# A change to a kernel

A Trainium2 kernel in raw Bass. Each change is traced through the code before it is run; then its result is given, and at the end why.

## The inputs

From the reference program:

~~~python
D_MODEL = 1024
BATCH = 1
SEQ = 256
DEPTH = 2
CHUNK = 64
Q_BLOCK = 128
N_A_LAYERS = (DEPTH + 1) // 2
N_B_LAYERS = DEPTH - N_A_LAYERS
A_HEADS = 16
A_HEAD_DIM = D_MODEL // A_HEADS
B_HEADS = 16
NOPE_DIM = 64
ROPE_DIM = 32
V_DIM = 64
Q_RANK = 768
KV_RANK = 256
ROPE_THETA = 10000.0
N_EXPERTS = 16
N_GROUPS = 4
EXPERTS_PER_GROUP = N_EXPERTS // N_GROUPS
GROUP_SCORE_TOP = 2
TOP_K = 2
D_EXPERT = 512
EPS = 1e-6
DEPTH_2 = 4
N_MIXERS = 3
N_RET = (DEPTH_2 + 2) // 3
N_MOBA = (DEPTH_2 + 1) // 3
N_DIFF = DEPTH_2 // 3
RET_HEADS = 4
RET_DK = D_MODEL // RET_HEADS
RET_DV = 2 * RET_DK
RET_CHUNK = 128
ROPE_BASE = 10000.0
ATTN_HEADS = 16
HEAD_DIM = D_MODEL // ATTN_HEADS
MOBA_BLOCK = 256
MOBA_TOPK = 3
MOBA_Q_CHUNK = 16
DIFF_HEADS = ATTN_HEADS // 2
DIFF_V_DIM = 2 * HEAD_DIM
ATTN_Q_BLOCK = 128
REL_BUCKETS = 32
REL_MAX_EXACT = REL_BUCKETS // 2
REL_MAX_DISTANCE = 1024
D_FF = 4 * D_MODEL
NEG = -1e30
_drawn_inputs = setup_inputs
def setup_inputs(seed=0):
    out = dict(first_inputs(seed))
    for name, value in second_inputs(seed + 1).items():
        if name != "x":
            out[name + "_2"] = value
    return out
def setup_inputs(seed=0):
    import zlib
    import numpy as np
    out = dict(_drawn_inputs(seed))
    spreads = {}
    factors = {'b_norm_g': 8.0,
     'b_q_norm_g': 8.0,
     'moba_q_norm_2': 8.0,
     'moba_k_norm_2': 8.0,
     'diff_q_norm_2': 8.0,
     'diff_k_norm_2': 8.0,
     'diff_subln_2': 22.395}
    for name, (base, spread) in spreads.items():
        noise = np.random.default_rng([zlib.crc32(name.encode()), seed]).standard_normal(out[name].shape)
        drawn = base * np.exp(spread * noise) if base else spread * noise
        out[name] = __import__('jax').numpy.asarray(drawn.astype(out[name].dtype))
    for name, factor in factors.items():
        out[name] = (out[name] * factor).astype(out[name].dtype)
    return out
~~~

## The kernel

This version passes the check below. Parts that the changes do not touch are left out, as marked.

~~~python
from contextlib import ExitStack
import numpy as np
import concourse.bass as bass
from concourse import mybir
F32 = mybir.dt.float32
F32R = mybir.dt.float32r
I32 = mybir.dt.int32
ALU = mybir.AluOpType
ACT = mybir.ActivationFunctionType
X = mybir.AxisListType.X
P = 128
S = 256
TB = S // P
D = 1024
KD = D // P
HEADS = 16
HD = D // HEADS
NOPE, ROPE = 64, 32
# ... lines 19 to 21 left out
EXPERTS, GROUPS = 16, 4
PER_GROUP = EXPERTS // GROUPS
# ... lines 24 to 29 left out
NEG = -1e30
RAW = 6
# ... lines 32 to 38 stand in the diff
MODS = 28
STAGES = {"a": range(4, 8), "out_a": range(8, 10), "moe0": range(10, 20),
# ... lines 41 to 43 left out
    return next(name for name, ms in STAGES.items() if m in ms)
# ... lines 45 to 51 left out
def shape_constants():
# ... lines 53 to 67 left out
    half = ROPE // 2
# ... lines 69 to 82 left out
        "slots": np.tile(np.arange((LIGHT + 2) * WIN, dtype=f)[None, :], (P, 1)),
# ... lines 84 to 96 left out
    def take(self, what, k=1):
        at = self.n.get(what, 0)
        self.n[what] = at + k
        return at
# ... lines 101 to 117 left out
def norm_plan(p, after, late=False):
    n = Phase()
    n.after, n.late = after, late
# ... lines 121 to 126 left out
    n.by_block = late
# ... lines 128 to 137 left out
    a.gate = None
# ... lines 139 to 143 left out
        a.gate = p.fills(1)[0]
# ... lines 145 to 147 left out
    a.update = p.take("update")
    return a
def experts_plan(p, layer, nth, order, router):
    m = Phase()
    m.nth, m.order = nth, order
    m.norm = Phase()
    m.norm.after = m.norm.turned_after = p.n["update"]
# ... lines 155 to 159 left out
    m.unit_use = [Use(p.take("use")) for _ in range(UNITS)]
# ... lines 161 to 167 stand in the diff
    filled = [0, 0]
# ... lines 169 to 175 stand in the diff
        if at:
# ... lines 177 to 195 stand in the diff
def mlp_plan(p, layer):
# ... lines 197 to 199 left out
    m.first, m.ready = p.take("gated", FF_PARTS), p.take("ready", FF_PARTS)
    m.first_up = p.take("wide", FF_PARTS - WIDE_FROM) - WIDE_FROM
    m.up, m.up_too, m.down = [], [], []
# ... lines 203 to 210 left out
    m.update = p.take("update")
# ... lines 212 to 228 left out
    r.update = p.take("update")
# ... lines 230 to 259 left out
    for at, (first, last) in zip(range(LIGHT * PER_GROUP, EXPERTS), ((0, 4), (4, 9), (9, 14), (14, 20))):
        p.moe0.halves[at] = halves[first:last]
    for at, k in zip((13, 14, 15), (3, 2, 2)):
# ... lines 263 to 266 left out
    lt.after = p.n["update"]
# ... lines 268 to 299 left out
def spread(ap, axis, n):
    shape = list(ap.shape)
    return ap.unsqueeze(axis).to_broadcast(shape[:axis] + [n] + shape[axis:])
def build(nc, w, table, out, rel_scratch):
    plan = make_plan()
    ctx = ExitStack()
    with ctx:
        def sb(name, shape, dt=F32):
            return ctx.enter_context(nc.sbuf_tensor(name, shape, dt))
        def sem(name):
            return ctx.enter_context(nc.semaphore(name))
# ... lines 311 to 315 left out
        hT = sb("hT", [P, 2, KD, S], F32R)
# ... lines 317 to 351 left out
        rope = sb("rope", [P, 2, TB, ROPE // 2])
# ... lines 353 to 364 stand in the diff
        ones_col = squares[:, 2 * P - 1:2 * P]
        causal, chunked = masks[:, 0:S], masks[:, S:2 * S]
        inv_rope = small[:, 0:ROPE // 2]
        descending, ascending, after_it = (small[:, ROPE // 2 + GROUPS * i:ROPE // 2 + GROUPS * (i + 1)] for i in range(3))
# ... lines 369 to 409 left out
        for name, at, k in (("moe0", 16896, 4), ("moe1", 12288, 2)):
# ... lines 411 to 413 left out
        SLOTS = LIGHT * WIN
# ... lines 415 to 418 left out
        sel = rounded[:, 12288:13568].rearrange("p (b t) -> p b t", b=TB)
# ... lines 420 to 433 stand in the diff
        r_g = work[:, 8192:12288].rearrange("p (b n) -> p b n", b=TB)
# ... lines 435 to 450 left out
        MOD = {0: 0, "kv": 48, 1: 64}
        SH1, SC1, G1, SH2, SC2, G2 = (k * KD for k in range(6))
        pairs = [ctx.enter_context(nc.psum_tensor(f"pair{i}", [P, 1024], F32)) for i in range(2)]
        Y = ctx.enter_context(nc.psum_tensor("Y", [P, 2048], F32))
# ... lines 455 to 467 left out
        high_ready = sem("high_ready")
        low_ready = sem("low_ready")
        piece_done = sem("piece_done")
# ... lines 471 to 492 left out
        gate_filled = sem("gate_filled")
        gate_taken = sem("gate_taken")
        y_added = sem("y_added")
# ... lines 496 to 511 left out
        here_ready = sem("here_ready")
# ... lines 513 to 518 stand in the diff
        tmp_made = sem("tmp_made")
# ... lines 520 to 526 stand in the diff
        mods_taken = sem("mods_taken")
# ... lines 528 to 563 left out
        def wait_piece(eng, s):
            eng.wait_ge(piece_done, s + 1)
# ... lines 566 to 591 left out
        def unit_gate(m, v):
            return pair(m.unit_use[v])[:, 0:512]
# ... lines 594 to 600 left out
        def y_half(w):
            return Y[:, (w % 2) * D:(w % 2 + 1) * D]
        def y_parts(w):
            if w < LIGHT:
                return y_light[0][w], y_light[1][w]
            return tuple(part[w - LIGHT].rearrange("p k t -> p (k t)") for part in y_heavy)
        def wait_taken(eng, m, w):
            eng.wait_ge(y_taken, max(count for _, wn, count in m.takes if wn == w))
        def wait_halves(eng, count):
            if count:
                eng.wait_ge(y_taken, count)
# ... lines 612 to 619 left out
        def row_blocks(name, r0, c0, at=None):
# ... lines 621 to 659 left out
        def _(sp):
            def source(what):
                kind = what[0]
                if kind in ("cols", "tok"):
                    _, name, at, j = what
                    m = w[name]
                    return m[at].rearrange("(k p) n -> p k n", p=P)[:, :, j * 512:(j + 1) * 512]
                if kind == "rows":
                    _, (name, at), j = what
# ... lines 669 to 675 stand in the diff
                    return w["kv_w_up"].rearrange("(k p) n -> p k n", p=P)
# ... lines 677 to 680 left out
            def load(c, src, halves=(0, 1)):
                k = src.shape[1]
                for h in halves:
# ... lines 684 to 695 left out
                    for q, (to, src_part) in enumerate(quarters):
                        sp.dma_start(to, src_part).then_inc(raw_loaded[s % RAW][q], 16)
# ... lines 698 to 711 stand in the diff
            sp.wait_ge(first_loaded[5], 16)
            load_range(0, 1)
            load(1, source(plan.streamed[1]), (0,))
            wait_mod(sp, 0, 4)
            for dst, src in needed_later:
                sp.dma_start(dst, src, allow_slow_non_contiguous=True).then_inc(later_loaded, 16)
            sp.wait_ge(first_loaded[2 * FIRST_MODS - 1], 16)
# ... lines 719 to 729 left out
        def _(pool):
# ... lines 731 to 794 left out
        def _(pe):
# ... lines 796 to 1039 left out
            def gate_rows(outs, at):
                for i, out in enumerate(outs):
                    for k in range(out.shape[1] // P):
                        j = at + i * (out.shape[1] // P) + k
                        last = nc.tensor.matmul(out[:, k * P:(k + 1) * P], mod[:, j:j + 1].to_broadcast([P, P]), ident,
                                                start=True, stop=True)
                return last
# ... lines 1047 to 1144 left out
            def place_tokens(m):
                use = m.ranks
                ones_m = ones_col.to_broadcast([P, P])
                here = [route[:, 4, 24 + GROUPS * b:24 + GROUPS * (b + 1)] for b in range(TB)]
                wait_free(pe, use)
                pe.wait_ge(here_ready, m.nth + 1)
                counts, first, second = (pair(use)[:, GROUPS * i:GROUPS * (i + 1)] for i in range(3))
# ... lines 1152 to 1156 left out
            def gather_tokens(m):
# ... lines 1158 to 1169 left out
                pe.wait_ge(xn_low_made, m.nth + 1)
                for j in range(2):
                    light(j, xn_low, False).then_inc(fill_done, 1)
                for j in range(2, KD // 2):
# ... lines 1174 to 1179 stand in the diff
                        nc.tensor.matmul(ps, xn_high[:, b, ks], sel[:, b, SLOTS:], start=(b == 0), stop=False)
                        last = nc.tensor.matmul(ps, xn_low[:, b, ks], sel[:, b, SLOTS:],
                                                start=False, stop=(b == TB - 1))
                last.then_inc(heavy_gathered, 1)
                use = m.places
                wait_free(pe, use)
                pe.wait_ge(share_ready, m.nth + 1)
# ... lines 1187 to 1195 left out
            def experts(m):
                turn_x(m.norm)
                route_product(m)
                keep_busy(8)
# ... lines 1200 to 1205 stand in the diff
                    for q in range(2):
# ... lines 1207 to 1228 left out
                def turn(units):
                    for v, _ in units:
                        pe.wait_ge(product_ready, m.first + v + 1)
                        for f in range(4):
                            last = nc.tensor.transpose(unit_up(m, v)[:, f * P:(f + 1) * P],
                                                       unit_prod[:, v % 2, f * P:(f + 1) * P], ident)
# ... lines 1235 to 1246 stand in the diff
                                wait_emptied(pe, m.unit_use[v])
                            for n in range(2):
# ... lines 1249 to 1255 stand in the diff
                        for v, w in units:
                            for n in range(2):
# ... lines 1258 to 1266 stand in the diff
                    pe.wait_ge(act_ready, m.acts + v + 1)
# ... lines 1268 to 1277 left out
                    return last
# ... lines 1279 to 1285 stand in the diff
                    if at == 0:
                        pe.wait_ge(win_ready, 6 * m.nth + 2)
                    if heavy:
                        pe.wait_ge(win_ready, 6 * m.nth + 6)
# ... lines 1290 to 1292 left out
                    if at == 0:
                        pe.wait_ge(win_ready, 6 * m.nth + 4)
                    into_hidden(m.gate[at], unit_gate, units, 1)
                    if heavy:
                        down(at - 1)
                        if at in m.evals:
                            modulate(at)
# ... lines 1300 to 1305 stand in the diff
                    if at and not heavy:
                        if at == 1:
                            pe.wait_ge(tmp_made, 2 * m.nth + 2)
                        down(at - 1)
                pe.wait_ge(act_ready, m.acts + UNITS)
# ... lines 1311 to 1317 stand in the diff
                for b in range(TB):
# ... lines 1319 to 1324 stand in the diff
            def mlp(m):
# ... lines 1326 to 1536 left out
        def _(se):
            links, fed = [0], [0]
            def link(ins):
                links[0] += 1
                ins.then_inc(achain, 1)
                se.wait_ge(achain, links[0])
# ... lines 1543 to 1663 left out
            def experts(m, layer):
# ... lines 1665 to 1675 left out
                def modulated_copy(dst, src, k):
                    at = MOD[layer] + SH2 + k
                    return nc.scalar.activation(dst, src, ACT.Identity, bias=mod[:, at:at + 1], scale=gain[:, k:k + 1])
                for j, use in enumerate(m.gather):
                    wait_full(se, use)
                    if j >= 2:
                        se.wait_ge(win_ready, 6 * m.nth + j - 1)
                    for i in range(2):
                        last = modulated_copy(win_tmp[:, j % 2, i, :], pair(use)[:, 512 * i:512 * i + SLOTS], 2 * j + i)
# ... lines 1685 to 1696 stand in the diff
                        nc.scalar.activation(gated_high[:, v % 2, :, 0:WIN], unit_up(m, v).rearrange("p (f t) -> p f t", f=4),
                                             ACT.Copy).then_inc(gated_high_made, 1)
                def gate_acts(units, piece):
                    wait_piece(se, piece)
# ... lines 1701 to 1726 stand in the diff
                        feed(2 * m.down[at - 1] + 5)
                        y_highs(at - 1)
                    feed(u + 5)
                    if at and not heavy:
                        feed(2 * m.down[at - 1] + 5)
                        y_highs(at - 1)
# ... lines 1733 to 1739 stand in the diff
                if layer:
                    wait_mod(se, STAGES["moe1"][-1], 8)
                    se.dma_start(final_gain, w["final_norm_g"].unsqueeze(0).to_broadcast([P, D])).then_inc(gain_loaded, 16)
                y_highs(EXPERTS - 1)
            def rel_step(m, j):
                if j == 4:
                    wait_emptied(se, m.rel)
                    se.dma_start(rel_scratch, spread(rel_rows, 1, P)).then_inc(rel_stored, 16)
# ... lines 1748 to 1933 left out
        def _(ve):
            links, fed, sums = [0], [0], [0]
            V = nc.vector
            def link(ins):
                links[0] += 1
                ins.then_inc(vchain, 1)
                ve.wait_ge(vchain, links[0])
# ... lines 1941 to 2108 left out
            def routing(m):
# ... lines 2110 to 2112 left out
                def fours(ap):
                    return ap.rearrange("p (g e) -> p g e", e=4)
# ... lines 2115 to 2127 left out
                first, here = R[4][:, 10:12], R[4][:, 24:32]
                def by_block(ap):
                    return ap.rearrange("p (b g) -> p b g", b=TB)
# ... lines 2131 to 2135 left out
                V.tensor_tensor(by_block(here), by_block(mark), spread(first, 2, GROUPS), ALU.is_equal).then_inc(here_ready, 1)
                ve.wait_ge(here_ready, m.nth + 1)
# ... lines 2138 to 2140 left out
                link(V.tensor_reduce(m1, fours(R[6]), X, ALU.max))
# ... lines 2142 to 2147 stand in the diff
                empties(m.ranks, V.tensor_copy(ranks[:], pair(m.ranks)[:, 0:3 * GROUPS]))
# ... lines 2149 to 2154 left out
                V.tensor_scalar(group_order[:, LIGHT:GROUPS], lead, -1.0, float(GROUPS),
                                ALU.mult, ALU.add).then_inc(order_ready, 1)
# ... lines 2157 to 2161 left out
                link(V.tensor_tensor(spots, spots, here, ALU.mult))
# ... lines 2163 to 2169 stand in the diff
                link(V.tensor_tensor(fours(R[8]), fours(R[7]), spread(m2, 2, 4), ALU.is_ge))
                link(V.tensor_tensor(fours(R[8]), fours(R[8]), spread(descending, 1, G8), ALU.mult))
# ... lines 2172 to 2187 stand in the diff
                                ALU.subtract).then_inc(gated_ready, 1)
            def experts(m, layer):
                if layer:
                    V.tensor_tensor(gain_b[:], cols[:, N1_G:N1_G + KD], cols[:, FINAL_G:FINAL_G + KD], ALU.mult)
                wait_emptied(ve, (plan.out_a_mods, plan.out_b_mods)[layer][1])
                V.scalar_tensor_tensor(gain[:], mod[:, MOD[layer] + SC2:MOD[layer] + SC2 + KD], 1.0,
                                       cols[:, FFN_G + layer * KD:FFN_G + (layer + 1) * KD],
                                       ALU.add, ALU.mult).then_inc(ffn_gain, 1)
# ... lines 2196 to 2213 left out
                for j, use in enumerate(m.gather):
# ... lines 2215 to 2217 left out
                    V.tensor_tensor(win_low[:, ks, :], win_tmp[:, j % 2], win_high[:, ks, :].bitcast(F32),
# ... lines 2219 to 2224 stand in the diff
                for wn in range(LIGHT + 2):
# ... lines 2226 to 2228 left out
                def heavy_parts(j):
                    ve.wait_ge(tmp_made, 2 * m.nth + 1 + j)
# ... lines 2231 to 2241 left out
                def products(at):
                    wait_piece(ve, 2 * m.up[at] + 1)
                    for v, wn in m.units[at]:
                        col = wn * PER_GROUP + m.order[at] % PER_GROUP
                        ve.wait_ge(act_ready, m.acts + v + 1)
# ... lines 2247 to 2288 stand in the diff
                        if len(halves) > 4:
# ... lines 2290 to 2296 left out
                        if at in m.evals:
                            evals[0] += 1
                            ve.wait_ge(modulated, FIRST_MODS + eval_base(m) + evals[0])
                            for i, n in enumerate(m.evals[at]):
                                last = add_bias(n, unit_gate(m, units[0][0])[:, 4 * i:4 * i + 4])
# ... lines 2302 to 2308 stand in the diff
                    feed(u + 5)
# ... lines 2310 to 2317 left out
                while halves:
                    one_half()
                feed(2 * m.down[-1] + 4)
                y_lows(EXPERTS - 1)
                for b, use in enumerate(m.scatter):
                    wait_full(ve, use)
                    empties(use, V.tensor_tensor(xn[:, b, :], gates[:, 1, :], pair(use)[:, :], ALU.mult))
                    wait_emptied(ve, use)
                    V.tensor_tensor(x[:, b, :], x[:, b, :], xn[:, b, :], ALU.add).then_inc(updated, 1)
# ... lines 2327 to 2663 left out
~~~

## The check

Each version is built for the chip and then run in the instruction-level simulator with its race detector on. The run must end, and the outputs must be finite and agree with the reference within bounds. A version can fail by a data race, a semaphore race, a deadlock, NaN or inf, wrong values, a read of memory that it has not written, or a refusal by the build. The simulator fills memory that was never written with NaN and refuses most reads of bytes that still belong to an earlier tile.

## Change 1, to the kernel above

~~~diff
--- before.py
+++ after.py
@@ -32,7 +32,7 @@
 HIGH = 3
 WIN = 128
 LIGHT = 3
-UNITS = 20
+UNITS = 19
 PIECE = 2048
 WIDE_FROM = 2
 FIRST_MODS = 4
@@ -161,7 +161,9 @@
     m.first = p.take("gated", UNITS)
     m.acts = nth * UNITS
     m.halves, m.evals = {}, {}
-    m.gate, m.up, m.down, m.units, m.starts, m.ends, m.needs, m.takes = [], [], [], [], [], [], [], []
+    m.gate, m.up, m.down, m.units, m.heavy, m.takes = [], [], [], [], [], []
+    m.starts, m.ends, m.needs = set(), set(), {}
+    in_half = [[], []]
     def is_heavy(at):
         return at < EXPERTS and order[at] >= LIGHT * PER_GROUP
     taken = p.n.get("take", 0)
@@ -169,7 +171,9 @@
     for at, e in enumerate(order):
         g, j = e // PER_GROUP, e % PER_GROUP
         v = sum(len(u) for u in m.units)
-        m.units.append([(v + i, LIGHT + i) for i in range(2)] if is_heavy(at) else [(v, g)])
+        m.heavy.append(is_heavy(at))
+        heavy_windows = range(LIGHT, LIGHT + 1 if j == PER_GROUP - 1 else LIGHT + 2)
+        m.units.append([(v + i, w) for i, w in enumerate(heavy_windows)] if is_heavy(at) else [(v, g)])
         m.gate.append(p.chunk("expert", "exp_w_gate", layer, g, j))
         if not is_heavy(at):
             m.up.append(p.chunk("expert", "exp_w_up", layer, g, j))
@@ -177,19 +181,29 @@
             m.down.append(p.chunk("expert", "exp_w_down", layer, order[at - 1] // PER_GROUP, order[at - 1] % PER_GROUP))
         if is_heavy(at):
             m.up.append(p.chunk("expert", "exp_w_up", layer, g, j))
-        m.starts.append(not (at and is_heavy(at - 1)) if is_heavy(at) else j == 0)
-        m.ends.append(not is_heavy(at + 1) if is_heavy(at) else j == PER_GROUP - 1)
-        m.needs.append(max(filled[w % 2] for _, w in m.units[at]) if m.starts[at] else 0)
-        if m.ends[at]:
-            for _, w in m.units[at]:
+        for _, w in m.units[at]:
+            in_half[w % 2].append((at, w))
+    for half in in_half:
+        for i, (at, w) in enumerate(half):
+            if i == 0 or half[i - 1][1] != w:
+                m.starts.add((at, w))
+            if i + 1 == len(half) or half[i + 1][1] != w:
+                m.ends.add((at, w))
+    for at in range(EXPERTS):
+        for _, w in m.units[at]:
+            if (at, w) in m.starts:
+                m.needs[at, w] = filled[w % 2]
+        for _, w in m.units[at]:
+            if (at, w) in m.ends:
                 taken += 1
                 filled[w % 2] = taken
                 m.takes.append((at, w, taken))
     p.n["take"] = taken
     m.down.append(p.chunk("expert", "exp_w_down", layer, order[-1] // PER_GROUP, order[-1] % PER_GROUP))
-    m.runs = [at for at in range(EXPERTS) if is_heavy(at) and m.ends[at]]
-    m.added = p.take("added", 2 if len(m.runs) > 1 else 0)
-    m.highs = p.take("y_high", LIGHT + 2)
+    m.runs = [[at for at, wn, _ in m.takes if wn == w] for w in range(LIGHT + 2)]
+    by_end = sorted(range(LIGHT + 2), key=lambda w: (m.runs[w][-1], w))
+    m.added = {w: p.take("added") for w in by_end if len(m.runs[w]) > 1}
+    m.high_nth = {w: p.take("y_high") for w in by_end}
     m.scatter = p.fills(TB)
     m.update = p.take("update")
     return m
@@ -353,12 +367,15 @@
         logs = sb("logs", [P, 3 * TB * HEADS])
         route = sb("route", [P, 10, TB * EXPERTS])
         group_order = sb("group_order", [P, GROUPS], I32)
+        heavy_order = sb("heavy_order", [P, PER_GROUP], I32)
         with nc.sbuf_tensor("rounded", [P, 19 * 1024], F32R) as rounded:
             pass
         work = sb("work", [P, 19 * 1024])
         ropew = route[:, 0:2, :].rearrange("p i (b n) -> p i b n", b=TB)
         logf, logw, cumq = (logs[:, TB * HEADS * i:TB * HEADS * (i + 1)].rearrange("p (b h) -> p b h", b=TB) for i in range(3))
         ranks, place = logs[:, 0:3 * GROUPS], logs[:, 12:52]
+        heavy_one, least_one, least, least_count = place[:, 32:36], logs[:, 80:84], logs[:, 84:85], logs[:, 85:86]
+        in_heavy, least_marks, move, other = logs[:, 86:88], logs[:, 88:92], logs[:, 92:94], logs[:, 94:96]
         share = logs[:, 52:60].rearrange("p (b e) -> p b e", b=TB)
         slot_share = logs[:, 60:80]
         ident, upto_m = squares[:, 0:P], squares[:, P:2 * P]
@@ -420,14 +437,14 @@
         sel_T = rounded[:, 13568:14848].rearrange("p (w t) -> p w t", w=LIGHT + 2)
         unit_act = work[:, 14848:15872].rearrange("p (s n) -> p s n", s=2)
         unit_prod = work[:, 15872:16896].rearrange("p (s n) -> p s n", s=2)
-        slots = work[:, 16896:16896 + (LIGHT + 2) * WIN]
+        slots = work[:, 18432:18432 + (LIGHT + 2) * WIN]
         win_tmp = work[:, 16896:18432].rearrange("p (s i t) -> p s i t", s=2, i=2)
         heavy_tmp = work[:, 2048:4096].rearrange("p (s i t) -> p s i t", s=2, i=4)
         y_light = ([rounded[:, a:a + D] for a in (0, 1024, 2048)],
                    [rounded[:, a:a + D] for a in (3072, 10240, 11264)])
         y_heavy = ([hT_high[:, 4 * i:4 * i + 4, :] for i in range(2)], [hT_low[:, 4 * i:4 * i + 4, :] for i in range(2)])
         final_gain = work[:, 8192:8192 + D]
-        y_acc = [work[:, a:a + D] for a in (16896, 17920)]
+        y_acc = {LIGHT + i: work[:, a:a + D] for i, a in enumerate((16896, 17920))}
         r_qT = work[:, 0:2048].rearrange("p (k t) -> p k t", k=8)
         r_kT = work[:, 2048:4096].rearrange("p (k t) -> p k t", k=8)
         r_v = work[:, 4096:8192].rearrange("p (b n) -> p b n", b=TB)
@@ -513,6 +530,10 @@
         order_ready = sem("order_ready")
         slots_loaded = sem("slots_loaded")
         sel_ready = sem("sel_ready")
+        users_ready = sem("users_ready")
+        users_counted = sem("users_counted")
+        heavy_order_ready = sem("heavy_order_ready")
+        heavy_sel_ready = sem("heavy_sel_ready")
         share_ready = sem("share_ready")
         xn_high_made = sem("xn_high_made")
         heavy_gathered = sem("heavy_gathered")
@@ -520,7 +541,6 @@
         win_ready = sem("win_ready")
         act_ready = sem("act_ready")
         turned = sem("turned")
-        window_done = sem("window_done")
         y_high_made = sem("y_high_made")
         y_taken = sem("y_taken")
         modulated = sem("modulated")
@@ -669,7 +689,8 @@
                     return w[name][at, j * 512:(j + 1) * 512, :].rearrange("(k p) n -> p k n", p=P)
                 if kind == "expert":
                     _, name, layer, g, j = what
-                    return w[name][layer, bass.ds(groups[g] * PER_GROUP + j, 1)].rearrange("e (k p) n -> p (e k) n", p=P)
+                    nth = heavies[j] if g == GROUPS - 1 else j
+                    return w[name][layer, bass.ds(groups[g] * PER_GROUP + nth, 1)].rearrange("e (k p) n -> p (e k) n", p=P)
                 if kind == "kv_down":
                     return w["kv_w_down"].rearrange("(k p) n -> p k n", p=P)
                 if kind == "kv_up":
@@ -698,14 +719,19 @@
             def load_range(a, b):
                 for c in range(a, b):
                     load(c, source(plan.streamed[c]))
-            groups = [0] * GROUPS
+            groups, heavies = [0] * GROUPS, [0] * PER_GROUP
             def load_experts(m):
                 sp.wait_ge(updated, TB * m.norm.after)
                 sp.dma_start(slots, table["slots"]).then_inc(slots_loaded, 16)
                 sp.wait_ge(order_ready, m.nth + 1)
                 for i in range(GROUPS):
                     groups[i] = sp.value_load(group_order[0:1, i:i + 1], min_val=0, max_val=GROUPS - 1)
-                load_range(m.gate[0], m.down[-1] + 1)
+                first_heavy = m.gate[m.heavy.index(True)]
+                load_range(m.gate[0], first_heavy)
+                sp.wait_ge(heavy_order_ready, m.nth + 1)
+                for j in range(PER_GROUP):
+                    heavies[j] = sp.value_load(heavy_order[0:1, j:j + 1], min_val=0, max_val=PER_GROUP - 1)
+                load_range(first_heavy, m.down[-1] + 1)
             sp.dma_start(x[:], w["x"][0].rearrange("(b p) n -> p b n", p=P)).then_inc(x_loaded, 16)
             for dst, src in needed_first:
                 sp.dma_start(dst, src, allow_slow_non_contiguous=True).then_inc(const_loaded, 16)
@@ -1174,6 +1200,18 @@
                     wait_free(pe, m.gather[j])
                     light(j, xn_high, True)
                     light(j, xn_low, False).then_inc(fill_done, 1)
+            def count_users(m):
+                ones_m = ones_col.to_broadcast([P, P])
+                users = [route[:, 6, EXPERTS * b:EXPERTS * (b + 1)] for b in range(TB)]
+                pe.wait_ge(users_ready, m.nth + 1)
+                counts, first, second = (Y[:, EXPERTS * i:EXPERTS * (i + 1)] for i in range(3))
+                nc.tensor.matmul(counts, ones_m, users[0], start=True, stop=False)
+                nc.tensor.matmul(counts, ones_m, users[1], start=False, stop=True)
+                nc.tensor.matmul(first, upto_m, users[0], start=True, stop=True)
+                nc.tensor.matmul(second, ones_m, users[0], start=True, stop=False)
+                nc.tensor.matmul(second, upto_m, users[1], start=False, stop=True).then_inc(users_counted, 1)
+            def gather_heavy(m):
+                pe.wait_ge(heavy_sel_ready, m.nth + 1)
                 for k in range(KD):
                     ps, ks = Y[:, k * S:(k + 1) * S], slice(k * P, (k + 1) * P)
                     for b in range(TB):
@@ -1200,6 +1238,7 @@
                 place_tokens(m)
                 keep_busy(10)
                 gather_tokens(m)
+                count_users(m)
                 def into_hidden(c, out, units, h):
                     s = 2 * c + h
                     high, low = high_piece(s, 4, 512), low_piece(s, 4, 512)
@@ -1235,12 +1274,10 @@
                         last.then_inc(turned, 1)
                 def down(at):
                     units = m.units[at]
-                    if m.starts[at]:
-                        wait_halves(pe, m.needs[at])
+                    wait_halves(pe, max(m.needs.get((at, w), 0) for _, w in units))
                     for h in range(2):
                         s = 2 * m.down[at] + h
                         high, low = high_piece(s, 2, D), low_piece(s, 2, D)
-                        first, end = m.starts[at] and h == 0, m.ends[at] and h == 1
                         wait_high(s)
                         for v, w in units:
                             if h == 0:
@@ -1249,7 +1286,7 @@
                                 y, ns = y_half(w)[:, n * 512:(n + 1) * 512], slice(n * 512, (n + 1) * 512)
                                 for k in range(2):
                                     nc.tensor.matmul(y, gated_high[:, v % 2, 2 * h + k, 0:WIN], high[:, k, ns],
-                                                     start=(first and k == 0), stop=False)
+                                                     start=((at, w) in m.starts and h == 0 and k == 0), stop=False)
                                     nc.tensor.matmul(y, gated_low[:, v % 2, 2 * h + k, 0:WIN], high[:, k, ns],
                                                      start=False, stop=False)
                         wait_low(s)
@@ -1258,9 +1295,7 @@
                                 y, ns = y_half(w)[:, n * 512:(n + 1) * 512], slice(n * 512, (n + 1) * 512)
                                 for k in range(2):
                                     last = nc.tensor.matmul(y, gated_high[:, v % 2, 2 * h + k, 0:WIN], low[:, k, ns],
-                                                            start=False, stop=(end and k == 1))
-                            if at == EXPERTS - 1 and h == 1 and w == LIGHT:
-                                last.then_inc(window_done, 1)
+                                                            start=False, stop=((at, w) in m.ends and h == 1 and k == 1))
                         last.then_inc(piece_done, 1)
                 def modulate(at):
                     v = m.units[at][0][0]
@@ -1279,7 +1314,7 @@
                 evals = 0
                 for at in range(EXPERTS):
                     units, earlier = m.units[at], m.units[at - 1] if at else []
-                    heavy, follows_heavy = len(units) > 1, len(earlier) > 1
+                    heavy, follows_heavy = m.heavy[at], at > 0 and m.heavy[at - 1]
                     gate_free(units)
                     if at - 1 in m.evals:
                         pe.wait_ge(mods_taken, eval_base(m) + evals)
@@ -1300,6 +1335,8 @@
                             evals += 1
                     elif at and not follows_heavy:
                         turn(earlier)
+                    if at == 0:
+                        gather_heavy(m)
                     up_free(units)
                     into_hidden(m.up[at], unit_up, units, 0)
                     into_hidden(m.up[at], unit_up, units, 1)
@@ -1311,7 +1348,7 @@
                 pe.wait_ge(mods_taken, eval_base(m) + evals)
                 last_units = m.units[EXPERTS - 1]
                 turn(last_units)
-                gate_rows([unit_gate(m, v) for v, _ in last_units], MOD[m.nth] + G2).then_inc(gate_filled, 1)
+                gate_rows([unit_gate(m, v) for v in (UNITS - 2, UNITS - 1)], MOD[m.nth] + G2).then_inc(gate_filled, 1)
                 down(EXPERTS - 1)
                 pe.wait_ge(gate_taken, m.nth + 1)
                 wait_taken(pe, m, LIGHT - 1)
@@ -1319,6 +1356,7 @@
                     for n in range(2):
                         return_tokens(b, n, range(LIGHT))
                 wait_taken(pe, m, LIGHT + 1)
+                wait_taken(pe, m, LIGHT)
                 for b in range(TB):
                     return_tokens(b, 0, range(LIGHT, LIGHT + 2))
                     return_tokens(b, 1, range(LIGHT, LIGHT + 2)).then_inc(fill_done, 1)
@@ -1685,12 +1723,13 @@
                     last.then_inc(emptied[use.u % 2], 1)
                     if j:
                         feed(2 * m.gate[0] + j)
-                se.wait_ge(heavy_gathered, m.nth + 1)
-                for j in range(2):
-                    for i in range(4):
-                        k = 4 * j + i
-                        last = modulated_copy(heavy_tmp[:, j, i, :], Y[:, k * S:(k + 1) * S], k)
-                    last.then_inc(tmp_made, 1)
+                def heavy_copies():
+                    se.wait_ge(heavy_gathered, m.nth + 1)
+                    for j in range(2):
+                        for i in range(4):
+                            k = 4 * j + i
+                            last = modulated_copy(heavy_tmp[:, j, i, :], Y[:, k * S:(k + 1) * S], k)
+                        last.then_inc(tmp_made, 1)
                 def gated_highs(units):
                     for v, _ in units:
                         se.wait_ge(turned, m.acts + v + 1)
@@ -1701,26 +1740,27 @@
                     for v, _ in units:
                         nc.scalar.activation(unit_act[:, v % 2], unit_gate(m, v), ACT.Silu).then_inc(act_ready, 1)
                 def y_highs(at):
-                    if not m.ends[at] or (len(m.units[at]) > 1 and at != m.runs[-1]):
-                        return
-                    for i, (_, w) in enumerate(m.units[at]):
+                    for _, w in m.units[at]:
+                        if at != m.runs[w][-1]:
+                            continue
                         src = y_half(w)
-                        if w >= LIGHT and len(m.runs) > 1:
-                            se.wait_ge(y_added, m.added + i + 1)
-                            src = y_acc[i]
-                        elif w == LIGHT:
-                            se.wait_ge(window_done, m.nth + 1)
+                        if w in m.added:
+                            se.wait_ge(y_added, m.added[w] + 1)
+                            src = y_acc[w]
                         else:
                             wait_piece(se, 2 * m.down[at] + 1)
                         nc.scalar.activation(y_parts(w)[0], src, ACT.Copy).then_inc(y_high_made, 1)
                 for at in range(EXPERTS):
                     units, earlier = m.units[at], m.units[at - 1] if at else []
-                    heavy, g, u = len(units) > 1, 2 * m.gate[at], 2 * m.up[at]
+                    heavy, g, u = m.heavy[at], 2 * m.gate[at], 2 * m.up[at]
+                    at_once = heavy or at > 0 and m.heavy[at - 1]
                     feed(g + 4)
-                    if heavy or len(earlier) > 1:
+                    if at == 0:
+                        heavy_copies()
+                    if at_once:
                         gated_highs(earlier)
                     feed(g + 5)
-                    if not heavy and len(earlier) == 1:
+                    if not at_once:
                         gated_highs(earlier)
                     gate_acts(units, g + 1)
                     if heavy:
@@ -1733,7 +1773,7 @@
                 last_units = m.units[EXPERTS - 1]
                 gated_highs(last_units)
                 se.wait_ge(gate_filled, m.nth + 1)
-                for i, (v, _) in enumerate(last_units):
+                for i, v in enumerate((UNITS - 2, UNITS - 1)):
                     last = nc.scalar.activation(gates[:, 1, 512 * i:512 * (i + 1)], unit_gate(m, v), ACT.Copy)
                 last.then_inc(gate_taken, 1)
                 feed(2 * m.down[-1] + 4)
@@ -2142,6 +2182,7 @@
                 link(V.tensor_tensor(fours(R[6]), fours(R[6]), spread(m1, 2, 4), ALU.is_equal))
                 link(V.scalar_tensor_tensor(R[7], R[6], NEG, sel_, ALU.mult, ALU.add))
                 link(V.tensor_reduce(m2, fours(R[7]), X, ALU.max))
+                in_heavy4 = R[3][:, 16:24]
                 lead, firsts, spare, late_ones = place[:, 0:1], place[:, 4:8], place[:, 8:12], place[:, 12:16]
                 own, base, spots, position = place[:, 16:20], place[:, 20:24], place[:, 24:32], place[:, 38:40]
                 wait_full(ve, m.ranks)
@@ -2163,7 +2204,7 @@
                 link(V.tensor_reduce(position, by_block(spots), X, ALU.add))
                 ve.wait_ge(slots_loaded, 16 * (m.nth + 1))
                 for b in range(TB):
-                    last = V.tensor_scalar(sel[:, b, :], slots, position[:, b:b + 1], None, ALU.is_equal)
+                    last = V.tensor_scalar(sel[:, b, 0:SLOTS], slots[:, 0:SLOTS], position[:, b:b + 1], None, ALU.is_equal)
                 last.then_inc(sel_ready, 1)
                 ve.wait_ge(xn_high_made, m.nth + 1)
                 V.tensor_tensor(xn_low, xn, xn_high.bitcast(F32), ALU.subtract).then_inc(xn_low_made, 1)
@@ -2172,16 +2213,65 @@
                 link(V.tensor_reduce(m1, fours(R[8]), X, ALU.max))
                 link(V.tensor_tensor(fours(R[8]), fours(R[8]), spread(m1, 2, 4), ALU.is_equal))
                 link(V.tensor_tensor(R[6], R[6], R[8], ALU.add))
-                link(V.tensor_tensor(fours(R[6]), fours(R[6]), spread(here, 2, 4), ALU.mult))
-                link(V.tensor_tensor(R[6], R[6], sc, ALU.mult))
-                link(V.tensor_reduce(R[5][:, 16:18], R[6].rearrange("p (b e) -> p b e", b=TB), X, ALU.add))
+                V.tensor_tensor(fours(R[6]), fours(R[6]), spread(here, 2, 4), ALU.mult).then_inc(users_ready, 1)
+                ve.wait_ge(users_ready, m.nth + 1)
+                link(V.tensor_tensor(R[1], R[6], sc, ALU.mult))
+                link(V.tensor_reduce(R[5][:, 16:18], R[1].rearrange("p (b e) -> p b e", b=TB), X, ALU.add))
                 link(V.reciprocal(R[5][:, 18:20], R[5][:, 16:18]))
-                link(V.tensor_tensor(R[9].rearrange("p (b e) -> p b e", b=TB), R[6].rearrange("p (b e) -> p b e", b=TB),
+                link(V.tensor_tensor(R[9].rearrange("p (b e) -> p b e", b=TB), R[1].rearrange("p (b e) -> p b e", b=TB),
                                      spread(R[5][:, 18:20], 2, EXPERTS), ALU.mult))
                 for b in range(TB):
                     last = V.tensor_reduce(share[:, b, :], R[9][:, b * EXPERTS:(b + 1) * EXPERTS].rearrange(
                         "p (g e) -> p e g", e=PER_GROUP), X, ALU.add)
-                last.then_inc(share_ready, 1)
+                link(last)
+                link(V.tensor_scalar(heavy_one, descending, lead, None, ALU.is_equal))
+                link(V.tensor_tensor(by_block(in_heavy4), by_block(here), spread(heavy_one, 1, TB), ALU.mult))
+                link(V.tensor_reduce(in_heavy, by_block(in_heavy4), X, ALU.add))
+            def order_heavy(m):
+                R = [route[:, k, :] for k in range(10)]
+                position = place[:, 38:40]
+                counted, chosen = route[:, 7:9, :].rearrange("p k n -> p (k n)")[:, 0:3 * EXPERTS], R[2][:, 0:12]
+                ve.wait_ge(users_counted, m.nth + 1)
+                link(V.tensor_tensor(counted.rearrange("p (i g j) -> p i g j", i=3, g=GROUPS),
+                                     Y[:, 0:3 * EXPERTS].rearrange("p (i g j) -> p i g j", i=3, g=GROUPS),
+                                     spread(spread(heavy_one, 1, 3), 3, PER_GROUP), ALU.mult))
+                link(V.tensor_reduce(chosen.rearrange("p (i j) -> p i j", i=3),
+                                     counted.rearrange("p (i g j) -> p i j g", i=3, g=GROUPS), X, ALU.add))
+                link(V.tensor_reduce(least_count, chosen[:, 0:4], X, ALU.min))
+                link(V.scalar_tensor_tensor(least_marks, chosen[:, 0:4], least_count, descending, ALU.is_le, ALU.mult))
+                link(V.tensor_reduce(least, least_marks, X, ALU.max))
+                link(V.tensor_scalar(least_one, descending, least, None, ALU.is_equal))
+                users4, users, is_user = R[2][:, 12:20], R[2][:, 20:22], R[2][:, 22:24]
+                both, marked = R[3][:, 0:16], R[7]
+                link(V.tensor_tensor(users4.rearrange("p (b j) -> p b j", b=TB), chosen[:, 4:12].rearrange("p (b j) -> p b j", b=TB),
+                                     spread(least_one, 1, TB), ALU.mult))
+                link(V.tensor_reduce(users, users4.rearrange("p (b j) -> p b j", b=TB), X, ALU.add))
+                link(V.tensor_tensor(both.rearrange("p (g j) -> p g j", g=GROUPS), spread(heavy_one, 2, PER_GROUP),
+                                     spread(least_one, 1, GROUPS), ALU.mult))
+                link(V.tensor_tensor(marked.rearrange("p (b e) -> p b e", b=TB), R[6].rearrange("p (b e) -> p b e", b=TB),
+                                     spread(both, 1, TB), ALU.mult))
+                link(V.tensor_reduce(is_user, marked.rearrange("p (b e) -> p b e", b=TB), X, ALU.add))
+                link(V.tensor_scalar(move, users, -1.0, least_count, ALU.mult, ALU.add))
+                link(V.tensor_tensor(other, users, position, ALU.subtract))
+                link(V.scalar_tensor_tensor(other, other, float(LIGHT * WIN - 1), move, ALU.add, ALU.subtract))
+                link(V.tensor_tensor(move, move, in_heavy, ALU.mult))
+                link(V.tensor_tensor(other, other, is_user, ALU.mult))
+                link(V.tensor_tensor(position, position, move, ALU.add))
+                link(V.tensor_tensor(position, position, other, ALU.add))
+                for b in range(TB):
+                    last = V.tensor_scalar(sel[:, b, SLOTS:], slots[:, SLOTS:], position[:, b:b + 1], None, ALU.is_equal)
+                last.then_inc(heavy_sel_ready, 1)
+                link(V.tensor_tensor(least_marks, least_one, after_it, ALU.mult))
+                V.tensor_tensor(heavy_order[:, 0:3], least_marks[:, 0:3], ascending[:, 0:3], ALU.add)
+                V.tensor_scalar(heavy_order[:, 3:4], least, -1.0, float(PER_GROUP), ALU.mult, ALU.add).then_inc(heavy_order_ready, 1)
+                swapped, change = R[2][:, 0:8], R[2][:, 8:16]
+                swapped3, change3 = (ap.rearrange("p (b j) -> p b j", b=TB) for ap in (swapped, change))
+                link(V.tensor_tensor(swapped3, spread(in_heavy, 2, PER_GROUP), spread(least_one, 1, TB), ALU.mult))
+                link(V.tensor_tensor(change3, spread(share[:, :, 3], 2, PER_GROUP), share, ALU.subtract))
+                link(V.tensor_tensor(change, change, swapped, ALU.mult))
+                link(V.tensor_tensor(share, share, change3, ALU.add))
+                link(V.tensor_reduce(R[2][:, 16:18], change3, X, ALU.add))
+                V.tensor_tensor(share[:, :, 3], share[:, :, 3], R[2][:, 16:18], ALU.subtract).then_inc(share_ready, 1)
             def gated_low_of(at):
                 ve.wait_ge(gated_high_made, at + 1)
                 V.tensor_tensor(gated_low[:, at % 2], prod[:], gated_high[:, at % 2].bitcast(F32),
@@ -2219,6 +2309,7 @@
                                     ALU.subtract).then_inc(win_ready, 1)
                     if j:
                         feed(2 * m.gate[0] + j)
+                order_heavy(m)
                 use = m.places
                 wait_full(ve, use)
                 V.tensor_copy(slot_share[:], pair(use)[:, 512:512 + (LIGHT + 2) * PER_GROUP])
@@ -2247,42 +2338,36 @@
                         V.scalar_tensor_tensor(unit_prod[:, v % 2], unit_up(m, v), slot_share[:, col:col + 1],
                                                unit_act[:, v % 2], ALU.mult, ALU.mult).then_inc(product_ready, 1)
                 def y_lows(at):
-                    if not m.ends[at]:
-                        return
-                    heavy = len(m.units[at]) > 1
-                    for i, (_, wn) in enumerate(m.units[at]):
-                        count = next(c for a, ww, c in m.takes if (a, ww) == (at, wn))
-                        if heavy and at != m.runs[-1]:
-                            if i == 0:
-                                wait_piece(ve, 2 * m.down[at] + 1)
-                            if at == m.runs[0]:
-                                V.tensor_copy(y_acc[i], y_half(wn)).then_inc(y_taken, 1)
-                            else:
-                                ve.wait_ge(y_taken, max(c for a, ww, c in m.takes if ww == wn and c < count))
-                                V.tensor_tensor(y_acc[i], y_acc[i], y_half(wn), ALU.add).then_inc(y_taken, 1)
+                    for a, wn, count in m.takes:
+                        if a != at:
                             continue
-                        src = y_half(wn)
-                        if heavy and len(m.runs) > 1:
-                            if wn == LIGHT:
-                                ve.wait_ge(window_done, m.nth + 1)
-                            else:
-                                wait_piece(ve, 2 * m.down[at] + 1)
-                            ve.wait_ge(y_taken, max(c for a, ww, c in m.takes if ww == wn and c < count))
-                            V.tensor_tensor(y_acc[i], y_acc[i], src, ALU.add).then_inc(y_added, 1)
-                            src = y_acc[i]
-                        ve.wait_ge(y_high_made, m.highs + wn + 1)
+                        src, runs = y_half(wn), m.runs[wn]
+                        if wn in m.added:
+                            wait_piece(ve, 2 * m.down[at] + 1)
+                            if at == runs[0]:
+                                V.tensor_copy(y_acc[wn], src).then_inc(y_taken, 1)
+                                continue
+                            ve.wait_ge(y_taken, max(c for _, ww, c in m.takes if ww == wn and c < count))
+                            added = V.tensor_tensor(y_acc[wn], y_acc[wn], src, ALU.add)
+                            if at != runs[-1]:
+                                added.then_inc(y_taken, 1)
+                                continue
+                            added.then_inc(y_added, 1)
+                            src = y_acc[wn]
+                        ve.wait_ge(y_high_made, m.high_nth[wn] + 1)
                         V.tensor_tensor(y_parts(wn)[1], src, y_parts(wn)[0].bitcast(F32),
                                         ALU.subtract).then_inc(y_taken, 1)
                 evals = [0]
                 for at in range(EXPERTS):
                     units, earlier = m.units[at], m.units[at - 1] if at else []
-                    heavy, g, u = len(units) > 1, 2 * m.gate[at], 2 * m.up[at]
+                    heavy, g, u = m.heavy[at], 2 * m.gate[at], 2 * m.up[at]
+                    at_once = heavy or at > 0 and m.heavy[at - 1]
                     halves = list(m.halves.get(at, []))
                     def one_half():
                         if halves:
                             mod_half(*halves.pop(0))
                     feed(g + 4)
-                    if heavy or len(earlier) > 1:
+                    if at_once:
                         gated_lows(earlier)
                     feed(g + 5)
                     if heavy:
@@ -2302,7 +2387,7 @@
                             last.then_inc(mods_taken, 1)
                         one_half()
                     else:
-                        if len(earlier) == 1:
+                        if not at_once:
                             gated_lows(earlier)
                         feed(u + 4)
                     products(at)
~~~

### Trace

1. Inventory, in the diff's order.
- `UNITS` goes 20 to 19.
- The plan: `starts`/`ends` become sets of (at, w), `needs` a dict. The heavy expert with `j == 3` gets window 3 only. `runs`, `added` and `high_nth` are per window.
- `heavy_order` is added, with scratch in `place` and `logs` 80:96. `slots` moves to work 18432:19072. `y_acc` becomes a dict.
- Semaphores `users_ready`, `users_counted`, `heavy_order_ready`, `heavy_sel_ready` are new; `window_done` goes.
- SP loads heavy experts through `heavies[j]`.
- PE: `count_users` writes Y 0:48. `gather_heavy` (heavy gather plus `places`) moves behind gate 0. `down`, the last gate rows and the final waits change.
- ACT: `heavy_copies` moves, and `y_highs` works per window.
- DVE: routing is split, `order_heavy` is new, `y_lows` works per window.

2. Unit count: 12 light + 3*2 + 1 = 19. The least used of four experts has at most half of the heavy group's choices: 2H/4 <= 128 users, which fits one window.

3. Space and bytes. `place[:, 32:36]` is logs 44:48, and `position` is logs 50:52. `share` is 52:60, `slot_share` 60:80, the new names 80:96, and logs is 96 wide. `slots` ends at 19072 of 19456. Does `win_tmp` (16896:18432) damage the late read of `slots[:, SLOTS:]` (18816:19072)? No, they are disjoint. `y_acc[4]` (17920:18944) overlaps slots only after the heavy selection is made. What else used 18432:19072 before the slots DMA is left out.

4. Count matmuls: three groups share one Y bank, each closed before the next `start=True`. Clearing bits leaves finished data alone, by the Trainium skill's PSUM page. `second` sets its own columns and then adds. DVE reads after `users_counted`, and PE rewrites Y only after `heavy_sel_ready`, so that bank is ordered. R[6] is kept because the product with `sc` now goes to R[1].

5. Shapes: `spread(spread(heavy_one, 1, 3), 3, 4)` is [P,3,4,4], matching Y as (3,4,4): three free dims, one PSUM input. `counted` uses R[7] and half of R[8]; `marked` overwrites R[7] after the linked reduce. These are legal.

6. Arithmetic. For a user: position + move + (users - position + 383 - move) = users + 383, slot 384 for the first if `upto_m` is inclusive (its table is left out). A non-user moves by L - users. Share: e gets share[3], and index 3 loses the difference, a swap. `heavy_order[i] = i + least_one*after_it` for i below 3, with `heavy_order[3]` = `PER_GROUP` - `least`, is that swap if `after_it` is 3,2,1,0 and `descending` 4,3,2,1; this table too is left out.

7. Deadlock around `gather_heavy`? PE at 0 does gate pieces g and g+1, whose parts were fed in the gather loops up to g+3. DVE runs `order_heavy` before `wait_full(ve, use)` for places. ACT's `feed(g + 4)` with three high slots needs at most piece g+1. SP stops at the first heavy gate only, and `heavy_order_ready` depends on no heavy weight. No cycle shows. Pair parity: places and unit 0 should sit in opposite pairs, and `emptied` is counted per pair, so the swapped order is harmless.

8. Last gate rows: units 17 and 18 hold opposite pairs. Unit 17's gate bank was last read by its Silu, covered by `act_ready, m.acts + UNITS`, and `gate_taken` protects it afterwards.

9. Windows, taking order 0..15 in moe0 (its halves sit on positions 12 to 15). Half 0: w0 at 0-3, w2 at 8-11, w4 at 12-14. Half 1: w1 at 4-7, w3 at 12-15. Takes: w0=1, w1=2, w2=3, w4=4 at expert 14, w3=5 at 15. `needs[12,3]=2`, `needs[12,4]=3`. `high_nth` runs w0,w1,w2,w4,w3, the order of ACT's writes. The counts agree, and PE waits for both w4 and w3 at the end.

10. Is it safe for w4 to end one expert early? Its result goes to element 1 of each list in `y_heavy`: `hT_high[:, 4:8, :]` and `hT_low[:, 4:8, :]`. Previously `y_highs` returned for heavy experts unless `at == m.runs[-1]`, after the last heavy expert had read its input. Now `at != m.runs[w][-1]` passes at 14 for w=4.

11. What lives in hT then? The heavy input is KD x 256 in high and low parts, 4096 words. `y_light` takes rounded 0:4096 and 10240:12288; the span between, 4096:10240, is exactly two KD*384 light windows; sel and sel_T take 12288:14848, unit buffers 14848:16896, moe0's modulation sums start at 16896. `hT` [P,2,8,256] is exactly 4096 words. The writing lines of `heavy_parts` are left out, but the sizes and the old late write both point at hT holding the heavy input for every k, with window 3 in columns 0:128.

12. Trip at=15 on PE: gate(15), `down(at - 1)` = down(14), modulate, then `into_hidden(m.up[15], unit_up, units, 0)` and half 1, which contract over all eight k blocks, 4..7 included. Trip at=15 on ACT: `feed(2 * m.down[at - 1] + 5)`, then `y_highs(14)`. w4 is not in `m.added` with one run, so only `wait_piece(se, 2 * m.down[14] + 1)` stands before the Copy into `hT_high[:, 4:8, :]`. That wait is met just when PE begins up(15). No wait covers pieces 2*up[15] and +1. DVE's `y_lows(14)` then overwrites `hT_low[:, 4:8, :]` similarly.

13. Does the feed close it? With three high slots, feeding down[14]'s second piece + 4 could at most imply early up pieces done. `feed(2*down+5)` with `up[15] = down[14]+1` means pieces up to 2*up+3 if inclusive, whose slot needs piece 2*up+0 done; half 1 (2*up+1) remains unread. If exclusive, even less is covered. Either way the second up half still reads k blocks 4..7.

14. Weighing: counts, arithmetic and progress look sound. The riskiest access is ACT's early write of window 4's result over hT while PE still reads expert 15's heavy input. On the inferred layout nothing orders the two, so the race detector should report it before any value is compared. The doubt is the hidden destination of `heavy_parts`. Forecast: a data race in moe0.

Verdict before the run: it fails with a data race (chance of passing: 22 in 100).

### Result

The version failed with a data race.

~~~text
RaceCondition: Single-core race (core 0)
READ(hT) without proper synchronization with prior op WRITE(hT) which is Activation instruction #404, but this READ is only synchronized with Activation instructions through #400.
Prior Instruction I-17076 : ACT Activation wait:S[piece_done]>=108 out=[dt.float32r@hT_set+1024:[[4096, 128], [1, 1024]]] in=[dt.float32@Y_set:[[2048, 128], [1, 1024]], 0, 1, 0] func=ActivationFunctionType.Copy  update:S[y_high_made]++1
Current Instruction I-5180 :  PE Matmult wait:S[high_ready]>=219 out=[dt.float32@pair0_set+512:[[1024, 128], [1, 512]]] in=[dt.float32r@w_high_set+2048:[[6144, 128], [1, 512]], dt.float32r@hT_set+1024:[[4096, 128], [1, 128]]] start_tensor_calc=False stop_tensor_calc=False tile_size=(128, 128) tile_position=(0, 0) 
~~~

## Trying a fix

Steps 10 to 13 found it: the message's Copy after `piece_done` 108 is window 4's result entering `hT` at +1024; the Matmult waiting for `high_ready` 219 is expert 15's second up half reading there. Repair: finish window 4 only after expert 15, freeing Y earlier where reused.

~~~diff
--- before.py
+++ after.py
@@ -195,13 +195,18 @@
                 m.needs[at, w] = filled[w % 2]
         for _, w in m.units[at]:
-            if (at, w) in m.ends:
+            if (at, w) in m.ends and (w != LIGHT + 1 or in_half[w % 2][-1] != (at, w)):
                 taken += 1
                 filled[w % 2] = taken
                 m.takes.append((at, w, taken))
+    tail = LIGHT + 1
+    reused = in_half[tail % 2][-1][1] != tail
+    m.kept = {wn: count for _, wn, count in m.takes if wn == tail and reused}
+    taken += 1
+    m.takes.append((EXPERTS - 1, tail, taken))
     p.n["take"] = taken
     m.down.append(p.chunk("expert", "exp_w_down", layer, order[-1] // PER_GROUP, order[-1] % PER_GROUP))
     m.runs = [[at for at, wn, _ in m.takes if wn == w] for w in range(LIGHT + 2)]
     by_end = sorted(range(LIGHT + 2), key=lambda w: (m.runs[w][-1], w))
-    m.added = {w: p.take("added") for w in by_end if len(m.runs[w]) > 1}
+    m.added = {w: p.take("added") for w in by_end if len(m.runs[w]) > 1 and w not in m.kept}
     m.high_nth = {w: p.take("y_high") for w in by_end}
     m.scatter = p.fills(TB)
@@ -1741,9 +1746,13 @@
                         nc.scalar.activation(unit_act[:, v % 2], unit_gate(m, v), ACT.Silu).then_inc(act_ready, 1)
                 def y_highs(at):
-                    for _, w in m.units[at]:
-                        if at != m.runs[w][-1]:
+                    for a, w, _ in m.takes:
+                        if a != at or at != m.runs[w][-1]:
                             continue
                         src = y_half(w)
-                        if w in m.added:
+                        if w in m.kept:
+                            wait_piece(se, 2 * m.down[at] + 1)
+                            se.wait_ge(y_taken, m.kept[w])
+                            src = y_acc[w]
+                        elif w in m.added:
                             se.wait_ge(y_added, m.added[w] + 1)
                             src = y_acc[w]
@@ -2343,5 +2352,5 @@
                             continue
                         src, runs = y_half(wn), m.runs[wn]
-                        if wn in m.added:
+                        if len(runs) > 1:
                             wait_piece(ve, 2 * m.down[at] + 1)
                             if at == runs[0]:
@@ -2349,9 +2358,10 @@
                                 continue
                             ve.wait_ge(y_taken, max(c for _, ww, c in m.takes if ww == wn and c < count))
-                            added = V.tensor_tensor(y_acc[wn], y_acc[wn], src, ALU.add)
-                            if at != runs[-1]:
-                                added.then_inc(y_taken, 1)
-                                continue
-                            added.then_inc(y_added, 1)
+                            if wn not in m.kept or at != runs[-1]:
+                                added = V.tensor_tensor(y_acc[wn], y_acc[wn], src, ALU.add)
+                                if at != runs[-1]:
+                                    added.then_inc(y_taken, 1)
+                                    continue
+                                added.then_inc(y_added, 1)
                             src = y_acc[wn]
                         ve.wait_ge(y_high_made, m.high_nth[wn] + 1)
~~~

Both writes of window 4 into `hT` now follow the last down piece of expert 15, hence its up reads. Where no later window uses the half, Y simply holds the sum; otherwise `y_acc` holds it and `y_taken` frees Y. Windows 3 and 4 finish in that order in plan, ACT and DVE. The second layer's left-out order, and a fault there hidden by this one, remain the main risks. A pass is likelier than not. Chance of passing: 69 in 100.

The patched version passed the check.

The run confirms that the reported fault is gone; the patched version was not run on a chip. The patch cures it: window 4's writes into `hT` now wait for expert 15's last down piece, somewhat later than the up reads alone require. The early finish of window 4 is given up. Where no later window uses the half but window 4 had an earlier run, Y alone does not hold the sum: `y_acc` holds the earlier part and the last `y_lows` adds Y to it. Whether either layer takes the `m.kept` branch rests on the left-out orders, so the pass may say nothing of that branch.

## Why change 1 failed

A result may replace bytes of a shared operand only after the last read of those bytes by any window. Before the change the heavy return in `y_highs` held window 4 back until expert 15, where the wait for that expert's last down piece followed its up reads.

The printed code and the message together decide the case. A chip would meet the fault too: the Trainium skill's overview says the engines synchronise only through semaphores, so PE can multiply outputs as tokens.

The trace in hindsight. Steps 10 to 12 decided it, and step 10 reads the old test rightly. Step 2 misnames its bound: 2H/4 is a quarter of the heavy group's 2H choices, which is half of its H tokens; the limit of 128 users stands. The other numbers recount correctly, among them 19 units, slots ending at 19072, 6144 words for the light windows, and 111 = 2 * 54 + 3 for the feed in step 13. Step 11 inferred the target of `heavy_parts` from sizes; the message settles that PE reads hT. Step 6 rested on left-out tables, step 7 on the pair of `places`, step 13 on the limit of `feed`; the patched version keeps those parts.

To carry over. When a change lets one window of a shared operand finish before the others, check every early result write into that operand's storage against the last read of those bytes by any remaining window, not only against its own product.
